# Two-layer trunk: gated FFNs, convolution-attention mixer, memory cross-attention, final RMS norm

A Trainium2 kernel in Tile, and a series of changes to it. Each change is traced through the code, then its result is given.

The kernel keeps the activations in eight [128, 512] tiles `x[j]` and, for each of two layers, runs a gated FFN, a mixer of convolution and causal attention, a cross-attention over `mem`, and a second gated FFN. `Weights` queues every weight block but `wf_raw` in the order of use, loads it by DMA into one of 12 `big` slots, and splits it into high and low float32r halves held in 3 `whi` and 3 `wlo` slots (those of the last four units in `big` slots), two units ahead of `take()`. TensorE accumulates three products per block into eight PSUM banks, while ScalarE and VectorE empty the banks into the 56 `t` slots. Most small parameters arrive through `load_small()` in `grow`, which `small()` transposes once into `gcol` during the first FFN. Accesses to the same bytes are ordered as the code lists them, and a slot passes on when the accesses of its earlier tile have finished.

## The inputs

The reference program's inputs, by name, type and shape:

~~~text
x: float32 [1, 512, 1024]
mem: float32 [1, 256, 1024]
g_ffn1: float32 [2, 1024]
w_ffn1_gu: float32 [2, 1024, 5632]
w_ffn1_down: float32 [2, 2816, 1024]
g_mix: float32 [2, 1024]
w_mix_in: float32 [2, 1024, 3080]
w_conv: float32 [2, 3, 512]
b_f: float32 [2, 8]
g_conv_out: float32 [2, 512]
g_att_out: float32 [2, 512]
w_mix_out: float32 [2, 1024, 1024]
g_xattn: float32 [2, 1024]
g_mem: float32 [2, 1024]
w_xq: float32 [2, 1024, 1024]
w_xkv: float32 [2, 1024, 2048]
w_xo: float32 [2, 1024, 1024]
g_ffn2: float32 [2, 1024]
w_ffn2_gu: float32 [2, 1024, 5632]
w_ffn2_down: float32 [2, 2816, 1024]
g_final: float32 [1024]
~~~

## The kernel

This version passes the check below.

~~~python
from contextlib import ExitStack
import concourse.bass as bass
import concourse.tile as tile
from concourse import mybir
from concourse._compat import with_exitstack
F32 = mybir.dt.float32
F32R = mybir.dt.float32r
AF = mybir.ActivationFunctionType
ALU = mybir.AluOpType
AX = mybir.AxisListType
PSUM = bass.MemoryType.PSUM
P = 128
D = 1024
S = 512
NM = 256
DEPTH = 2
DFF = 2816
KD = D // P
CW = 512
NT = S // P
NH = 8
NXH = 4
EPS = 1e-6
CHUNKS = (256, 512, 512, 512, 512, 512)
C_ID, C_ONE, C_MASK, C_COEF = 0, 128, 256, 768
N_COEF = 12
N_CONST = C_COEF + N_COEF
BIG_BUFS = 12
UNIT_BUFS = 3
AHEAD = 2
T_BUFS = 56
class Weights:
    def __init__(self, nc, big_pool, unit_pool):
        self.nc, self.big_pool, self.unit_pool = nc, big_pool, unit_pool
        self.raws, self.units, self.limits = [], [], []
        self.loaded = self.freed = self.split = self.taken = 0
        self.tiles, self.ready = {}, {}
        self.limit, self.slow = 0, 0
    def big(self, shape, dt=F32):
        return self.big_pool.tile(
            list(shape), dt, name="big", tag="big", padded_shape=[P, 1024 // shape[2] , shape[2]]
        )
    def raw(self, w, k0, nk, *cols):
        limit = self.limit
        if self.slow:
            self.slow -= 1
            limit = min(limit, self.limits[-1])
        self.limits.append(limit)
        self.raws.append((w, k0, nk, cols))
        return len(self.raws) - 1
    def unit(self, r, pre=None, after=None, keep=False):
        self.units.append((r, pre, after or (lambda: self.free(r)), keep))
    def block(self, w, k0, nk, *cols):
        self.unit(self.raw(w, k0, nk, *cols))
    def quads(self, w, c0, n):
        r, tmp = {}, {}
        def raw(q, h):
            r[q, h] = self.raw(w, 2 * h + (4 if q[0] == "2" else 0), 2, (c0 + (DFF if q[1] == "2" else 0), n))
        def tt(out, a, b, op):
            self.nc.vector.tensor_tensor(out=out, in0=a, in1=b, op=op)
            return out
        def block(q, h):
            return self.tiles[r[q, h]]
        def keep():
            pass
        def t3(h):
            tmp[h] = self.big((P, 2, n))
            return tt(tmp[h], block("22", h), block("12", h), ALU.subtract)
        def t2(h):
            return tt(tmp[h], tmp[h], block("11", h), ALU.add)
        def t1(h):
            return tt(block("11", h), block("12", h), block("11", h), ALU.subtract)
        def t4(h):
            return tt(block("21", h), block("21", h), tmp.pop(h), ALU.subtract)
        def freeing(*qs):
            return lambda: [self.free(r[q]) for q in qs]
        def product(i):
            for h in range(2):
                if i == 1:
                    raw("11", h)
                    self.unit(r["11", h], None, keep)
                elif i == 7:
                    raw("22", h)
                    raw("12", h)
                    self.unit(None, lambda h=h: t3(h), keep)
                elif i == 2:
                    raw("21", h)
                    self.unit(r["21", h], None, keep)
                elif i == 6:
                    self.unit(None, lambda h=h: t2(h), keep)
                elif i == 5:
                    self.unit(None, lambda h=h: t1(h), freeing(("11", h), ("12", h)))
                elif i == 4:
                    self.unit(None, lambda h=h: t4(h), freeing(("21", h)))
                else:
                    self.unit(r["22", h], None, freeing(("22", h)))
        return product
    def free(self, r):
        del self.tiles[r]
        self.freed += 1
        self.load()
    def load(self, most=None):
        while self.loaded < len(self.raws) and self.loaded - self.freed < self.limits[self.loaded]:
            if most is not None and self.loaded >= most:
                break
            w, k0, nk, cols = self.raws[self.loaded]
            t = self.big((P, nk, sum(n for _, n in cols)))
            at = 0
            for c0, n in cols:
                self.nc.sync.dma_start(
                    out=t[:, :, at : at + n],
                    in_=w[k0 * P : (k0 + nk) * P, c0 : c0 + n].rearrange("(k p) c -> p k c", p=P),
                )
                at += n
            self.tiles[self.loaded] = t
            self.loaded += 1
    def prefetch(self, n=AHEAD):
        while self.split < len(self.units) and self.split < self.taken + n:
            r, pre, after, keep = self.units[self.split]
            src = pre() if pre else self.tiles[r]
            if keep:
                hi, lo = (self.big(src.shape, F32R) for _ in range(2))
            else:
                k, m = src.shape[1:]
                hi, lo = (
                    self.unit_pool.tile([P, k, m], F32R, name=e, tag=e, padded_shape=[P, 1024 // m, m])
                    for e in ("whi", "wlo")
                )
            self.nc.scalar.copy(out=hi, in_=src)
            self.nc.vector.tensor_tensor(out=lo, in0=src, in1=hi.bitcast(F32), op=ALU.subtract)
            self.ready[self.split] = (hi, lo)
            self.split += 1
            after()
    def take(self):
        self.prefetch(1)
        u = self.ready.pop(self.taken)
        self.taken += 1
        self.prefetch()
        return u
@with_exitstack
def trunk(ctx, tc, a, consts, out):
    nc = tc.nc
    cpool = ctx.enter_context(tc.tile_pool(name="cpool", bufs=1))
    big_pool = ctx.enter_context(tc.tile_pool(name="big", bufs=BIG_BUFS))
    unit_pool = ctx.enter_context(tc.tile_pool(name="unit", bufs=UNIT_BUFS))
    tpool = ctx.enter_context(tc.tile_pool(name="t", bufs=T_BUFS))
    spool = ctx.enter_context(tc.tile_pool(name="small", bufs=8))
    pspool = ctx.enter_context(tc.tile_pool(name="ps", bufs=8, space=PSUM))
    def T(dt=F32, shape=(P, 512)):
        return tpool.tile(list(shape), dt, name="t", tag="t")
    def SM(n):
        return spool.tile([P, n], F32, name="s", tag="s", padded_shape=[P, 8])
    def PS():
        return pspool.tile([P, 512], F32, name="ps", tag="ps")
    mm = nc.tensor.matmul
    def mm3(ps, lhs, rhs, first, last):
        pairs = ((lhs[0], rhs[0]), (lhs[0], rhs[1]), (lhs[1], rhs[0]))
        for i, (x, y) in enumerate(pairs):
            mm(ps, x, y, start=first and i == 0, stop=last and i == 2)
    def split(src, shape=(P, 512), n=None):
        hi, lo = T(F32R, shape), T(F32R, shape)
        h, l = (hi, lo) if n is None else (hi[:, :n], lo[:, :n])
        nc.scalar.copy(out=h, in_=src)
        nc.vector.tensor_tensor(out=l, in0=src, in1=h.bitcast(F32), op=ALU.subtract)
        return hi, lo
    def split_scaled(src, col, shape=(P, 512), hi=None, lo=None):
        if hi is None:
            hi, lo = T(F32R, shape), T(F32R, shape)
        nc.scalar.activation(out=hi, in_=src, func=AF.Copy, scale=col)
        nc.vector.scalar_tensor_tensor(
            out=lo, in0=src, scalar=col, in1=hi.bitcast(F32), op0=ALU.mult, op1=ALU.subtract
        )
        return hi, lo
    cst = cpool.tile([P, N_CONST], F32, name="cst")
    nc.sync.dma_start(out=cst[:, :C_MASK], in_=consts[:, :C_MASK])
    ident = cst[:, C_ID : C_ID + P]
    ones = cst[:, C_ONE : C_ONE + P]
    def coef(i, n=1):
        return cst[:, C_COEF + i : C_COEF + i + n]
    warm = cpool.tile([1, 1], F32, name="warm")
    nc.vector.memset(warm, 0.0)
    nc.scalar.activation(out=warm, in_=warm, func=AF.Silu)
    names = ("g_ffn1", "g_mix", "g_xattn", "g_mem", "g_ffn2")
    grow = cpool.tile([P, P], F32, name="grow")
    nc.vector.memset(grow, 0.0)
    gcol = cpool.tile([P, P], F32, name="gcol")
    grow1 = cpool.tile([16, P], F32, name="grow1")
    nc.scalar.dma_start(out=grow1, in_=a["g_ffn1"].rearrange("l (j p) -> (l j) p", p=P))
    bf_row = cpool.tile([1, DEPTH * NH], F32, name="bf_row")
    def load_small():
        for i, n in enumerate(names):
            if i:
                nc.sync.dma_start(
                    out=grow[16 * i : 16 * i + 16, :], in_=a[n].rearrange("l (j p) -> (l j) p", p=P)
                )
        nc.sync.dma_start(
            out=grow[88:96, :], in_=a["g_conv_out"].rearrange("l (j p) -> (l j) p", p=P)
        )
        nc.sync.dma_start(
            out=grow[96:104, :], in_=a["g_att_out"].rearrange("l (j p) -> (l j) p", p=P)
        )
        nc.sync.dma_start(
            out=grow[104:128, :], in_=a["w_conv"].rearrange("l k (j p) -> (l k j) p", p=P)
        )
        nc.sync.dma_start(out=bf_row, in_=a["b_f"].rearrange("(o l) h -> o (l h)", o=1))
        nc.sync.dma_start(out=cst[:, C_MASK:], in_=consts[:, C_MASK:])
    xin = {}
    def load_x(h):
        for u in range(2):
            both = big_pool.tile([P, 2, 512], F32, name="big", tag="big")
            nc.sync.dma_start(
                out=both,
                in_=a["x"][0, u * 256 : (u + 1) * 256, h * 512 : (h + 1) * 512].rearrange(
                    "(t p) c -> p t c", p=P
                ),
            )
            for t in range(2):
                xin[2 * u + t, h] = both[:, t, :]
    load_x(0)
    W = Weights(nc, big_pool, unit_pool)
    for l in range(DEPTH):
        for which in (1, 2):
            gu, dn = a[f"w_ffn{which}_gu"][l], a[f"w_ffn{which}_down"][l]
            if which == 2:
                w_in, w_out = a["w_mix_in"][l], a["w_mix_out"][l]
                W.limit = 4
                for k in range(4):
                    W.block(w_in, 2 * k, 2, (2560, 512))
                for kind, i in MIX:
                    W.block(w_in, 0, KD, (MIX_COL[kind] + P * i, P))
                for c in range(KD):
                    W.block(a["w_xkv"][l], 0, KD, (P * c, P))
                for c in range(KD):
                    W.block(w_out, 0, KD, (P * c, P))
                for c in range(2):
                    for k in range(4):
                        W.block(a["w_xkv"][l], 2 * k, 2, (D + 512 * c, 512))
                W.limit = BIG_BUFS - 4
                for n in ("w_xq", "w_xo"):
                    for c in range(KD):
                        W.block(a[n][l], 0, KD, (P * c, P))
                W.slow = 10
            W.limit = BIG_BUFS - 2
            product = {}
            for op, c, i in ffn_plan():
                c0 = sum(CHUNKS[:c])
                if op == "plain":
                    W.block(gu, 2 * i, 2, (c0, 256), (DFF + c0, 256))
                elif op == "product":
                    if c not in product:
                        product[c] = W.quads(gu, c0, CHUNKS[c])
                    product[c](i)
                elif op == "down" and l == DEPTH - 1 and which == 2 and c == len(CHUNKS) - 1:
                    W.limit = 4
                    W.unit(W.raw(dn, c0 // P + 2 * (i % 2), 2, (512 * (i // 2), 512)), keep=True)
                elif op == "down":
                    W.block(dn, c0 // P, CHUNKS[c] // P, (256 * i, 256))
    W.load(2)
    load_x(1)
    W.load()
    load_small()
    gps = PS()
    nc.tensor.transpose(gps[:, :16], grow1, ident[:16, :16])
    nc.vector.tensor_copy(out=gcol[:, :16], in_=gps[:, :16])
    def small():
        ps = PS()
        nc.tensor.transpose(ps[:, :P], grow, ident)
        nc.vector.tensor_copy(out=gcol[:, 16:], in_=ps[:, 16:P])
        for l in range(DEPTH):
            for q in range(8):
                nc.vector.tensor_copy(
                    out=bf_rep[:, l, q], in_=bf_v[:, l, :].unsqueeze(2).broadcast_to([1, NH, 2])
                )
        for l in range(DEPTH):
            mm(
                ps[:, P + l : P + l + 1], bf_rep[:, l].rearrange("o q h d -> o (q h d)"),
                ones[0:1, 0:1], start=True, stop=True,
            )
        nc.vector.tensor_copy(out=bf_col, in_=ps[:, P : P + DEPTH])
    def gain(n, l, j):
        return gcol[:, 16 * names.index(n) + 8 * l + j :][:, :1]
    def col(i):
        return gcol[:, i : i + 1]
    bf_rep = cpool.tile([1, DEPTH, 8, NH, 2], F32, name="bf_rep")
    bf_v = bf_row.rearrange("o (l h) -> o l h", l=DEPTH)
    bf_col = cpool.tile([P, DEPTH], F32, name="bf_col")
    mhalf = cpool.tile([P, NT], F32, name="mhalf")
    nc.vector.memset(mhalf, -0.5)
    class Norm:
        def __init__(self, width):
            self.width, self.acc = width, None
        def add(self, src):
            sq = T()
            nc.scalar.activation(out=sq, in_=src, func=AF.Square)
            if self.acc is None:
                self.acc = sq
            else:
                nc.vector.tensor_add(out=self.acc, in0=self.acc, in1=sq)
        def column(self):
            ps = PS()
            for t in range(NT):
                nc.tensor.transpose(
                    ps[:, t * P : (t + 1) * P], self.acc[:, t * P : (t + 1) * P], ident
                )
            v = SM(NT)
            nc.vector.tensor_reduce(
                out=v, in_=ps.rearrange("p (t f) -> p t f", t=NT), axis=AX.X, op=ALU.add
            )
            nc.vector.tensor_scalar(
                out=v, in0=v, scalar1=1.0 / self.width, scalar2=EPS, op0=ALU.mult, op1=ALU.add
            )
            self.r = SM(NT)
            nc.gpsimd.tensor_tensor(out=self.r, in0=v, in1=mhalf, op=ALU.pow)
            self.acc = None
        def spread(self):
            ps = PS()
            for t in range(NT):
                nc.tensor.transpose(
                    ps[:, t * P : (t + 1) * P], self.r[:, t : t + 1].broadcast_to([P, P]), ident
                )
            self.rb = T()
            nc.scalar.copy(out=self.rb, in_=ps)
    class Normed:
        def __init__(self, g):
            self.g, self.norm, self.h = g, Norm(D), [None] * KD
        def add(self, j):
            self.h[j] = split_scaled(x[j], self.g(j))
            self.norm.add(x[j])
    def normed(n, l):
        return Normed(lambda j: gain(n, l, j))
    def project(ps, w, h, c0=0, ks=None, nk=KD, first=None, last=None, n=512):
        ks = range(nk) if ks is None else ks
        for k in ks:
            mm3(
                ps[:, :n], [u[:, k, c0 : c0 + P] for u in w], [u[:, :n] for u in h[k]],
                first=(k == 0) if first is None else first and k == ks[0],
                last=(k == nk - 1) if last is None else last and k == ks[-1],
            )
    class FfnNormed:
        def __init__(self, g):
            self.g, self.norm = g, Norm(D)
            self.f, self.h, self.s, self.made = {}, {}, {}, {}
        def add(self, j):
            f = self.f[j] = T()
            nc.scalar.activation(out=f, in_=x[j], func=AF.Copy, scale=self.g(j))
            self.h[j] = split(f)
            self.norm.add(x[j])
        def part(self, i, k):
            if i in (1, 2, 4):
                half = slice(256, 512) if i == 4 else slice(0, 256)
                return [e[:, half] for e in self.h[k if i == 1 else k + 4]]
            return [e[:, k % 2, :] for e in self.made[i, k // 2]]
        def prepare(self, i):
            for k in range(4):
                a, b = self.f[k], self.f.get(k + 4)
                if i == 7:
                    s = self.s[k] = T()
                    o = s[:, :256]
                    nc.vector.tensor_sub(out=o, in0=a[:, :256], in1=a[:, 256:])
                elif i == 6:
                    s = self.s[k]
                    o = s[:, 256:]
                    nc.vector.tensor_add(out=s[:, :256], in0=a[:, 256:], in1=b[:, 256:])
                    nc.vector.tensor_sub(out=o, in0=s[:, :256], in1=a[:, :256])
                elif i == 5:
                    o = self.s[k][:, :256]
                else:
                    o = self.s.pop(k)[:, 256:]
                    nc.vector.tensor_sub(out=o, in0=b[:, :256], in1=o)
                    del self.f[k], self.f[k + 4]
                if k % 2 == 0:
                    self.made[i, k // 2] = T(F32R, (P, 2, 256)), T(F32R, (P, 2, 256))
                hi, lo = self.part(i, k)
                nc.scalar.copy(out=hi, in_=o)
                nc.vector.tensor_tensor(out=lo, in0=o, in1=hi.bitcast(F32), op=ALU.subtract)
    def ffn_normed(n, l):
        return FfnNormed(lambda j: gain(n, l, j))
    def swiglu_half(n, after=None, early=None):
        s, act, turned, banks = {}, {}, {}, []
        def product(c, i):
            m = CHUNKS[c]
            bank = [PS()[:, :m] for _ in range(2)]
            for h in range(2):
                w = W.take()
                for k in range(2):
                    for e in range(2):
                        mm3(
                            bank[e], [z[:, e * P : (e + 1) * P] for z in n.part(i, 2 * h + k)],
                            [z[:, k, :] for z in w], h == k == 0, h == k == 1,
                        )
            if c == 1 and i == 1:
                n.prepare(3)
            r = n.norm.r
            for e in range(2):
                ps = bank[e]
                if i in (1, 7):
                    s[i, e] = T()[:, :m]
                    nc.scalar.copy(out=s[i, e], in_=ps)
                elif i == 2:
                    act[c, e] = g = T()[:, :m]
                    nc.vector.tensor_add(out=g, in0=ps, in1=s[1, e])
                    nc.scalar.activation(out=g, in_=g, func=AF.Silu, scale=r[:, e : e + 1])
                elif i == 6:
                    v = s[1, e]
                    nc.vector.tensor_add(out=v, in0=ps, in1=v)
                    nc.vector.tensor_add(out=s[7, e], in0=v, in1=s[7, e])
                elif i == 5:
                    s[5, e] = T()[:, :m]
                    nc.vector.tensor_add(out=s[5, e], in0=ps, in1=s[7, e])
                    nc.vector.tensor_add(out=s[1, e], in0=ps, in1=s[1, e])
                elif i == 4:
                    act[c, 2 + e] = g = s.pop((7, e))
                    nc.vector.tensor_add(out=g, in0=ps, in1=g)
                    nc.scalar.activation(out=g, in_=g, func=AF.Silu, scale=r[:, 2 + e : 3 + e])
                    nc.vector.scalar_tensor_tensor(
                        out=g, in0=s.pop((5, e)), scalar=r[:, 2 + e : 3 + e], in1=g,
                        op0=ALU.mult, op1=ALU.mult,
                    )
                else:
                    v, g = s.pop((1, e)), act[c, e]
                    nc.vector.tensor_add(out=v, in0=ps, in1=v)
                    nc.vector.scalar_tensor_tensor(
                        out=g, in0=v, scalar=r[:, e : e + 1], in1=g, op0=ALU.mult, op1=ALU.mult
                    )
        def plain(i):
            if not i:
                banks.extend(PS() for _ in range(NT))
            w = W.take()
            if early and i == 1:
                early()
            for k in range(2):
                for t in range(NT):
                    mm3(
                        banks[t], [z[:, t * P : (t + 1) * P] for z in n.h[2 * i + k]],
                        [z[:, k, :] for z in w], i == k == 0, i == 3 and k == 1,
                    )
            if i == 2:
                n.norm.column()
            if i:
                n.prepare({1: 7, 2: 6, 3: 5}[i])
            if i == 3:
                r = n.norm.r
                for t in range(NT):
                    act[0, t] = g = T()[:, :256]
                    nc.scalar.activation(out=g, in_=banks[t][:, :256], func=AF.Silu, scale=r[:, t : t + 1])
                    nc.vector.scalar_tensor_tensor(
                        out=g, in0=banks[t][:, 256:], scalar=r[:, t : t + 1], in1=g,
                        op0=ALU.mult, op1=ALU.mult,
                    )
                banks.clear()
        def turn(c):
            g = [act.pop((c, t)) for t in range(NT)]
            turned[c] = []
            for f in range(CHUNKS[c] // P):
                ps = PS()
                for t in range(NT):
                    nc.tensor.transpose(ps[:, t * P : (t + 1) * P], g[t][:, f * P : (f + 1) * P], ident)
                turned[c].append(split(ps))
        def down(c, i):
            nk = CHUNKS[c] // P
            w = W.take()
            for e in range(2):
                j = 2 * i + e
                ps = PS()
                project(ps, w, turned[c], c0=e * P, nk=nk)
                nc.vector.scalar_tensor_tensor(
                    out=x[j], in0=ps, scalar=0.5, in1=x[j], op0=ALU.mult, op1=ALU.add
                )
                if c == len(CHUNKS) - 1:
                    after.add(j)
            if i == 3:
                del turned[c]
        def leave(c):
            xs, gfin = {}, [T(), T()]
            for h in range(2):
                g = a["g_final"][h * 512 : (h + 1) * 512].rearrange("(o d) -> o d", o=1)
                nc.sync.dma_start(out=gfin[h], in_=g.broadcast_to([P, 512]))
            for h in range(2):
                for t in range(NT):
                    ps = PS()
                    for j in range(4):
                        nc.tensor.transpose(
                            ps[:, j * P : (j + 1) * P], x[4 * h + j][:, t * P : (t + 1) * P], ident
                        )
                    xs[t, h] = T()
                    nc.scalar.copy(out=xs[t, h], in_=ps)
            turn(c)
            w = [W.take() for _ in range(4)]
            for t in range(NT):
                ss, v, r = SM(2), SM(1), SM(1)
                for h in range(2):
                    ps, o = PS(), xs[t, h]
                    for k in range(4):
                        mm3(
                            ps, [e[:, t * P : (t + 1) * P] for e in turned[c][k]],
                            [e[:, k % 2, :] for e in w[2 * h + k // 2]], k == 0, k == 3,
                        )
                    nc.vector.scalar_tensor_tensor(
                        out=o, in0=ps, scalar=0.5, in1=o, op0=ALU.mult, op1=ALU.add
                    )
                    sq = T()
                    nc.scalar.activation(out=sq, in_=o, func=AF.Square, accum_out=ss[:, h : h + 1])
                nc.vector.tensor_add(out=v, in0=ss[:, 0:1], in1=ss[:, 1:2])
                nc.vector.tensor_scalar(
                    out=v, in0=v, scalar1=1.0 / D, scalar2=EPS, op0=ALU.mult, op1=ALU.add
                )
                nc.gpsimd.tensor_tensor(out=r, in0=v, in1=mhalf[:, 0:1], op=ALU.pow)
                for h in range(2):
                    o = xs.pop((t, h))
                    nc.vector.scalar_tensor_tensor(
                        out=o, in0=o, scalar=r, in1=gfin[h],
                        op0=ALU.mult, op1=ALU.mult,
                    )
                    nc.sync.dma_start(
                        out=out[0, t * P : (t + 1) * P, h * 512 : (h + 1) * 512], in_=o
                    )
        for op, c, i in ffn_plan():
            if after is None and c == len(CHUNKS) - 1 and op != "product":
                if op == "turn":
                    leave(c)
                continue
            if op == "plain":
                plain(i)
            elif op == "product":
                product(c, i)
            elif op == "turn":
                turn(c)
                if early and c == 2:
                    small()
            else:
                down(c, i)
        n.h.clear()
        n.made.clear()
    class Conv:
        def __init__(self, l, n):
            self.l, self.n, self.norm, self.y = l, n, Norm(CW), []
            self.rb2 = T()
            nc.scalar.activation(out=self.rb2, in_=n.norm.rb, func=AF.Square)
        def step(self, kind, i):
            ps = PS()
            project(ps, W.take(), self.n.h)
            t = T()
            if kind == "zc":
                nc.vector.tensor_mul(out=t, in0=ps, in1=self.rb2)
                self.c = t
                return
            if kind == "zb":
                nc.vector.tensor_mul(out=t, in0=ps, in1=self.n.norm.rb)
                nc.vector.tensor_mul(out=t, in0=t, in1=self.u)
                self.norm.add(t)
                self.y.append(t)
                return
            nc.vector.tensor_mul(out=t, in0=ps, in1=self.c)
            self.u = o = T()
            tap = [col(104 + 12 * self.l + 4 * k + i) for k in range(3)]
            nc.scalar.activation(out=o, in_=t, func=AF.Copy, scale=tap[2])
            for s, w in ((1, tap[1]), (2, tap[0])):
                nc.vector.scalar_tensor_tensor(
                    out=o[:, s:], in0=t[:, : 512 - s], scalar=w, in1=o[:, s:], op0=ALU.mult, op1=ALU.add
                )
    def scaled(y, norm, base):
        for i, t in enumerate(y):
            nc.vector.scalar_tensor_tensor(
                out=t, in0=t, scalar=col(base + i), in1=norm.rb, op0=ALU.mult, op1=ALU.mult
            )
            yield split(t)
    def forget_bias(l, n, ps, q):
        z, ab = T(), T()
        nc.vector.tensor_mul(out=z, in0=ps, in1=n.norm.rb)
        bf = bf_col[:, l : l + 1]
        nc.vector.tensor_scalar(out=z, in0=z, scalar1=bf, scalar2=None, op0=ALU.add)
        nc.vector.scalar_tensor_tensor(out=ab, in0=z, scalar=-1.0, in1=z, op0=ALU.mult, op1=ALU.min)
        nc.vector.tensor_scalar(out=z, in0=z, scalar1=0.0, scalar2=None, op0=ALU.min)
        nc.scalar.activation(out=ab, in_=ab, func=AF.Exp)
        nc.scalar.activation(out=ab, in_=ab, func=AF.Ln, bias=1.0)
        nc.vector.tensor_sub(out=z, in0=z, in1=ab)
        c = T()
        nc.vector.memset(ab, 1.0)
        nc.vector.tensor_tensor_scan(out=c, data0=ab, data1=z, initial=0.0, op0=ALU.mult, op1=ALU.add)
        hi = T(F32R)
        nc.scalar.copy(out=hi, in_=c)
        nc.vector.tensor_scalar(out=c, in0=c, scalar1=coef(0), scalar2=None, op0=ALU.mult)
        nc.vector.scalar_tensor_tensor(
            out=c, in0=hi.bitcast(F32), scalar=coef(1), in1=c, op0=ALU.mult, op1=ALU.add
        )
        for b in (0, 64):
            r = slice(64 - b, 128 - b)
            nc.vector.tensor_scalar(
                out=q[b][r, 1, :], in0=c[r, :], scalar1=coef(2)[r], scalar2=coef(3)[r],
                op0=ALU.mult, op1=ALU.add,
            )
        nc.vector.tensor_scalar(
            out=c, in0=c, scalar1=coef(4), scalar2=coef(5), op0=ALU.mult, op1=ALU.add
        )
        return c
    def by_size(a, b, c):
        return [a[:, :P], b[:, : 2 * P], a[:, P:], c]
    def pair():
        both = W.big((P, 2, 512), F32R)
        return both[:, 0, :], both[:, 1, :]
    def mixer(l, n, after):
        wf_raw = spool.tile([P, KD, NH], F32, name="wf_raw", tag="wf_raw", bufs=1)
        nc.sync.dma_start(
            out=wf_raw, in_=a["w_mix_in"][l][:, 3072:3080].rearrange("(k p) c -> p k c", p=P)
        )
        pv = [PS() for _ in range(NT)]
        for c in range(4):
            w = W.take()
            for k2 in range(2):
                kk = 2 * c + k2
                for t in range(NT):
                    mm3(
                        pv[t], [e[:, t * P : (t + 1) * P] for e in n.h[kk]], [e[:, k2, :] for e in w],
                        kk == 0, kk == KD - 1,
                    )
        n.norm.column()
        wf2 = spool.tile([P, KD, NH, 2], F32, name="wf2", tag="wf2", bufs=1)
        nc.vector.tensor_copy(out=wf2, in_=wf_raw.unsqueeze(3).broadcast_to([P, KD, NH, 2]))
        wf = [unit_pool.tile([P, KD, P], F32R, name=f"w{e}", tag=f"w{e}") for e in ("hi", "lo")]
        rep = wf2.rearrange("p k h d -> p k (h d)").unsqueeze(2).broadcast_to([P, KD, 8, 16])
        w4 = [e.rearrange("p k (q c) -> p k q c", q=8) for e in wf]
        nc.scalar.copy(out=w4[0], in_=rep)
        nc.vector.tensor_tensor(out=w4[1], in0=rep, in1=w4[0].bitcast(F32), op=ALU.subtract)
        pf = PS()
        project(pf, wf, n.h)
        n.norm.spread()
        v = []
        for t in range(NT):
            both = W.big((P, 8, 128), F32R)
            hi, lo = both[:, :, :64], both[:, :, 64:]
            split_scaled(
                pv[t].rearrange("p (h d) -> p h d", h=NH), n.norm.r[:, t : t + 1], hi=hi, lo=lo
            )
            v.append(both)
        conv = Conv(l, n)
        q, k = ({b: W.big((P, 2, 512), F32R) for b in (0, 64)} for _ in range(2))
        wsm, wt = {}, {}
        y = [None] * 4
        norm = Norm(CW)
        c = []
        def head_rows(kind, p):
            ps = PS()
            project(ps, W.take(), n.h)
            t = T()
            nc.vector.scalar_tensor_tensor(
                out=t, in0=ps, scalar=64 ** -0.5 if kind == "q" else 1.0, in1=n.norm.rb,
                op0=ALU.mult, op1=ALU.mult,
            )
            if kind == "k" and p == 0:
                c.append(forget_bias(l, n, pf, q))
            for b in (0, 64):
                r, o = slice(b, b + 64), slice(64 - b, 128 - b)
                if kind == "q":
                    nc.scalar.copy(
                        out=q[b][r, :, :], in_=t[r, :].unsqueeze(1).broadcast_to([64, 2, 512])
                    )
                    nc.vector.tensor_tensor(
                        out=q[b][o, 0, :], in0=t[r, :], in1=q[b][r, 0, :].bitcast(F32), op=ALU.subtract
                    )
                else:
                    hi = k[b][r, 0, :]
                    nc.scalar.copy(out=hi, in_=t[r, :])
                    nc.vector.tensor_tensor(
                        out=k[b][r, 1, :], in0=t[r, :], in1=hi.bitcast(F32), op=ALU.subtract
                    )
                    nc.scalar.copy(out=k[b][o, 0, :], in_=t[r, :])
                    nc.scalar.activation(
                        out=k[b][o, 1, :], in_=c[0][o, :], func=AF.Copy, scale=coef(6 + p)[o]
                    )
        def scores(h):
            b = 64 * (h % 2)
            den, inv = SM(NT), SM(NT)
            w, pss = by_size(T(), T(), T()), by_size(PS(), PS(), PS())
            for t in range(NT):
                m = (t + 1) * P
                ts_, o, ps = slice(t * P, m), w[t], pss[t]
                for e in range(2):
                    mm(ps, q[b][:, e, ts_], k[b][:, e, :m], start=not e, stop=e == 1)
                neg = SM(1)
                nc.vector.tensor_tensor_reduce(
                    out=o, in0=ps, in1=cst[:, C_MASK + 512 - m : C_MASK + 512],
                    scale=-1.0, scalar=3.0e38, op0=ALU.add, op1=ALU.min, accum_out=neg,
                )
                nc.scalar.activation(
                    out=o, in_=o, func=AF.Exp, bias=neg, scale=-1.0, accum_out=den[:, t : t + 1]
                )
            nc.vector.reciprocal(out=inv, in_=den)
            for t in range(NT):
                nc.gpsimd.tensor_tensor(
                    out=w[t], in0=w[t], in1=inv[:, t : t + 1].broadcast_to([P, (t + 1) * P]), op=ALU.mult
                )
            wsm[h] = w
        def turn(h):
            w = wsm.pop(h)
            his, los, pss = ([f() for _ in range(3)] for f in (lambda: T(F32R), lambda: T(F32R), PS))
            for kt, ps in enumerate(by_size(*pss)[::-1]):
                for t in range(kt, NT):
                    nc.tensor.transpose(
                        ps[:, (t - kt) * P : (t - kt + 1) * P],
                        w[t][:, kt * P : (kt + 1) * P], ident,
                    )
            for i, m in ((2, 512), (1, 256), (0, 512)):
                hi, lo, ps = his[i][:, :m], los[i][:, :m], pss[i][:, :m]
                nc.scalar.copy(out=hi, in_=ps)
                nc.vector.tensor_tensor(out=lo, in0=ps, in1=hi.bitcast(F32), op=ALU.subtract)
            wt[h] = list(zip(by_size(*his)[::-1], by_size(*los)[::-1]))
        def weigh(h):
            p, b = h // 2, 64 * (h % 2)
            w = wt.pop(h)
            ps = PS()
            for kt in range(NT):
                for e in range(2):
                    mm(
                        ps[:, kt * P :], v[kt][:, h, :], w[kt][e],
                        start=kt == e == 0, stop=kt == NT - 1 and e == 1,
                    )
            if not b:
                y[p] = T()
            o = y[p][b : b + 64, :]
            nc.scalar.copy(out=o, in_=ps[64:, :])
            nc.vector.tensor_add(out=o, in0=ps[:64, :], in1=o)
            if b:
                norm.add(y[p])
        jobs = list(MIX)
        def job(n):
            for _ in range(n):
                kind, i = jobs.pop(0)
                (head_rows if kind in "qk" else conv.step)(kind, i)
        job(MIX_FIRST)
        for h in range(NH + 2):
            if h < NH:
                scores(h)
            job(MIX_STEP[h])
            if h >= 2:
                weigh(h - 2)
            if 1 <= h <= NH:
                turn(h - 1)
            if h == 4:
                memory_load()
            if h == 6:
                memory_norm()
            if h == 8:
                m = memory(l)
        n.h = None
        conv.norm.column()
        kT = memory_keys(m, 0, 2)
        conv.norm.spread()
        norm.column()
        kT += memory_keys(m, 2, 2)
        norm.spread()
        yc = list(scaled(conv.y, conv.norm, 88 + 4 * l))
        kT += memory_keys(m, 4, 2)
        ya = list(scaled(y, norm, 96 + 4 * l))
        kT += memory_keys(m, 6, 2)
        y = yc + ya
        for j in range(KD):
            ps = PS()
            project(ps, W.take(), y)
            nc.vector.tensor_add(out=x[j], in0=ps, in1=x[j])
            after.add(j)
        return kT, memory_values(m)
    mem_in = {}
    def memory_load():
        for t in range(2):
            for h in range(2):
                mem_in[t, h] = T()
                nc.sync.dma_start(
                    out=mem_in[t, h], in_=a["mem"][0, t * P : (t + 1) * P, h * 512 : (h + 1) * 512]
                )
    def memory_norm():
        for t in range(2):
            ss = SM(2)
            for h in range(2):
                sq = T()
                nc.scalar.activation(
                    out=sq, in_=mem_in[t, h], func=AF.Square, accum_out=ss[:, h : h + 1]
                )
            v, r = SM(1), SM(1)
            nc.vector.tensor_add(out=v, in0=ss[:, 0:1], in1=ss[:, 1:2])
            nc.vector.tensor_scalar(
                out=v, in0=v, scalar1=1.0 / D, scalar2=EPS, op0=ALU.mult, op1=ALU.add
            )
            nc.gpsimd.tensor_tensor(out=r, in0=v, in1=mhalf[:, 0:1], op=ALU.pow)
            for h in range(2):
                nc.vector.tensor_scalar(
                    out=mem_in[t, h], in0=mem_in[t, h], scalar1=r, scalar2=None, op0=ALU.mult
                )
    def memory(l):
        m = []
        for jj in range(4):
            ps = PS()
            for e in range(2):
                j = 2 * jj + e
                for t in range(2):
                    nc.tensor.transpose(
                        ps[:, (2 * e + t) * P : (2 * e + t + 1) * P],
                        mem_in[t, j // 4][:, (j % 4) * P : (j % 4 + 1) * P], ident,
                    )
            hi, lo = (e.rearrange("p (e m) -> p e m", e=2) for e in pair())
            for e in range(2):
                split_scaled(
                    ps[:, e * NM : (e + 1) * NM], gain("g_mem", l, 2 * jj + e),
                    hi=hi[:, e, :], lo=lo[:, e, :],
                )
                m.append((hi[:, e, :], lo[:, e, :]))
        mem_in.clear()
        return m
    def memory_keys(m, j0, nj):
        kT = []
        for jj in range(j0 // 2, (j0 + nj) // 2):
            hi, lo = T(F32R, (P, 2, NM)), T(F32R, (P, 2, NM))
            for e in range(2):
                ps = PS()
                project(ps, W.take(), m, n=NM)
                nc.scalar.copy(out=hi[:, e, :], in_=ps[:, :NM])
                nc.vector.tensor_tensor(
                    out=lo[:, e, :], in0=ps[:, :NM], in1=hi[:, e, :].bitcast(F32), op=ALU.subtract
                )
                kT.append((hi[:, e, :], lo[:, e, :]))
        return kT
    def memory_values(m):
        v = [[None, None], [None, None]]
        for c in range(2):
            pv = [PS(), PS()]
            for kc in range(4):
                w = W.take()
                for t in range(2):
                    for k2 in range(2):
                        kk = 2 * kc + k2
                        mm3(
                            pv[t], [e[:, t * P : (t + 1) * P] for e in m[kk]], [e[:, k2, :] for e in w],
                            kk == 0, kk == KD - 1,
                        )
            for t in range(2):
                v[t][c] = split(pv[t])
        return v
    def cross_attention(l, n, kT, v, after):
        q = [None] * KD
        o = [None] * KD
        pq = []
        def query(j):
            ps = PS()
            project(ps, W.take(), n.h)
            if j == 0:
                n.norm.column()
            if j == 1:
                n.norm.spread()
            pq.append((j, ps))
            while pq and j >= 1:
                i, ps = pq.pop(0)
                t = T()
                nc.vector.scalar_tensor_tensor(
                    out=t, in0=ps, scalar=256 ** -0.5, in1=n.norm.rb, op0=ALU.mult, op1=ALU.mult
                )
                q[i] = hi, lo = pair()
                nc.scalar.copy(out=hi, in_=t)
                nc.vector.tensor_tensor(out=lo, in0=t, in1=hi.bitcast(F32), op=ALU.subtract)
        def scores(h):
            den, neg = SM(NT), SM(NT)
            out = []
            for tt in range(2):
                ps = PS()
                p3 = ps.rearrange("p (t m) -> p t m", t=2)
                for e in range(2):
                    t = 2 * tt + e
                    for d in range(2):
                        j = 2 * h + d
                        mm3(
                            p3[:, e, :], [z[:, t * P : (t + 1) * P] for z in q[j]], kT[j], d == 0, d == 1
                        )
                nc.vector.tensor_reduce(
                    out=neg[:, 2 * tt : 2 * tt + 2], in_=p3, axis=AX.X, op=ALU.max, negate=True
                )
                w = T(shape=(P, 2, NM))
                for e in range(2):
                    t = 2 * tt + e
                    nc.scalar.activation(
                        out=w[:, e, :], in_=p3[:, e, :], func=AF.Exp, bias=neg[:, t : t + 1],
                        accum_out=den[:, t : t + 1],
                    )
                out.append(w)
            inv = SM(NT)
            nc.vector.reciprocal(out=inv, in_=den)
            for tt in range(2):
                nc.gpsimd.tensor_tensor(
                    out=out[tt], in0=out[tt],
                    in1=inv[:, 2 * tt : 2 * tt + 2].unsqueeze(2).broadcast_to([P, 2, NM]), op=ALU.mult,
                )
            return out
        def turn(w):
            out = []
            for mt in range(2):
                ps = PS()
                for t in range(NT):
                    nc.tensor.transpose(
                        ps[:, t * P : (t + 1) * P], w[t // 2][:, t % 2, mt * P : (mt + 1) * P], ident
                    )
                out.append(split(ps))
            return out
        def weigh(h, w):
            for d in range(2):
                c0 = (h % 2) * 256 + d * P
                ps = PS()
                for mt in range(2):
                    mm3(ps, [e[:, c0 : c0 + P] for e in v[mt][h // 2]], w[mt], mt == 0, mt == 1)
                o[2 * h + d] = split(ps)
        ws, wt = {}, {}
        for h in range(NXH):
            query(2 * h)
            if h >= 2:
                weigh(h - 2, wt.pop(h - 2))
            if h >= 1:
                ws[h - 1] = scores(h - 1)
            query(2 * h + 1)
            if h >= 1:
                wt[h - 1] = turn(ws.pop(h - 1))
        n.h = None
        ws[3] = scores(3)
        weigh(2, wt.pop(2))
        pss = [PS() for _ in range(2)]
        ww = [W.take() for _ in range(2)]
        project(pss[0], ww[0], o, ks=range(0, 6), first=True, last=False)
        wt[3] = turn(ws.pop(3))
        project(pss[1], ww[1], o, ks=range(0, 6), first=True, last=False)
        weigh(3, wt.pop(3))
        def done(j, ps):
            nc.vector.tensor_add(out=x[j], in0=ps, in1=x[j])
            after.add(j)
        ps2, w2 = PS(), W.take()
        project(ps2, w2, o, ks=range(0, 6), first=True, last=False)
        for i in range(2):
            project(pss[i], ww[i], o, ks=range(6, 8), first=False, last=True)
            done(i, pss[i])
        project(ps2, w2, o, ks=range(6, 8), first=False, last=True)
        done(2, ps2)
        for j in range(3, KD):
            ps = PS()
            project(ps, W.take(), o)
            done(j, ps)
    x = [cpool.tile([P, 512], F32, name=f"x{j}") for j in range(KD)]
    n = ffn_normed("g_ffn1", 0)
    def bring(js):
        for j in js:
            ps = PS()
            for t in range(NT):
                nc.tensor.transpose(
                    ps[:, t * P : (t + 1) * P], xin[t, j // 4][:, (j % 4) * P : (j % 4 + 1) * P], ident
                )
            nc.vector.tensor_copy(out=x[j], in_=ps)
            n.add(j)
    def second():
        bring(range(4, KD))
        xin.clear()
    bring(range(4))
    W.prefetch()
    early = second
    for l in range(DEPTH):
        n2 = normed("g_mix", l)
        swiglu_half(n, n2, early)
        early = None
        n3 = normed("g_xattn", l)
        kv = mixer(l, n2, n3)
        n4 = ffn_normed("g_ffn2", l)
        cross_attention(l, n3, *kv, n4)
        if l == DEPTH - 1:
            swiglu_half(n4)
        else:
            n = ffn_normed("g_ffn1", l + 1)
            swiglu_half(n4, n)
MIX_COL = {"q": 1536, "k": 2048, "zc": 512, "zv": 1024, "zb": 0}
_CONV = [(n, i) for i in range(4) for n in ("zc", "zv", "zb")]
_HEADS = [[("q", p), ("k", p)] for p in range(4)]
MIX = (
    _HEADS[0] + _CONV[:4] + _HEADS[1] + _CONV[4:6] + _HEADS[2] + _CONV[6:8] + _HEADS[3] + _CONV[8:]
)
MIX_FIRST = 5
MIX_STEP = [1, 3, 1, 3, 1, 3, 1, 1, 1, 0]
def ffn_plan():
    out, last = [("plain", 0, i) for i in range(4)], len(CHUNKS) - 1
    for c in range(1, len(CHUNKS)):
        d = [("down", c - 1, i) for i in range(4)]
        p = {i: ("product", c, i) for i in range(1, 8)}
        t = ("turn", c - 1, 0)
        out += [p[1], t, p[7], d[0], p[2], d[1], p[6], d[2], p[5], p[4], p[3], d[3]]
    out += [("turn", last, 0)] + [("down", last, i) for i in range(4)]
    return out
_INS = [
    "x", "mem", "g_ffn1", "w_ffn1_gu", "w_ffn1_down", "g_mix", "w_mix_in", "w_conv", "b_f",
    "g_conv_out", "g_att_out", "w_mix_out", "g_xattn", "g_mem", "w_xq", "w_xkv", "w_xo",
    "g_ffn2", "w_ffn2_gu", "w_ffn2_down", "g_final",
]
def _constants():
    import numpy as np
    c = np.zeros((P, N_CONST), np.float32)
    i = np.arange(P)
    c[:, C_ID : C_ID + P] = np.eye(P)
    c[:, C_ONE : C_ONE + P] = 1.0
    c[:, C_MASK + 384 : C_MASK + 512] = np.where(i[None, :] > i[:, None], -3.0e38, 0.0)
    odd, block, head = i % 2, (i // 16) % 4, (i % 16) // 2
    k = C_COEF
    c[:, k] = odd
    c[:, k + 1] = np.where(odd, -1.0, 1.0)
    c[:, k + 2] = block == 0
    c[:, k + 3] = block == 1
    c[:, k + 4] = -1.0 * (block == 1)
    c[:, k + 5] = block == 0
    for p in range(4):
        c[:, k + 6 + p] = head == 2 * p + (i < 64)
    return c
def kernel(**inputs):
    import numpy as np
    import concourse.bacc as bacc
    from concourse.bass_utils import run_bass_kernel_spmd
    nc = bacc.Bacc("TRN2", target_bir_lowering=False, num_devices=1)
    arrays, aps = {}, {}
    for name in _INS:
        v = np.ascontiguousarray(inputs[name])
        arrays[f"in_{name}"] = v
        aps[name] = nc.dram_tensor(
            f"in_{name}", v.shape, mybir.dt.from_np(v.dtype), kind="ExternalInput"
        ).ap()
    arrays["in_consts"] = _constants()
    consts = nc.dram_tensor("in_consts", (P, N_CONST), F32, kind="ExternalInput").ap()
    out = nc.dram_tensor("out_0", (1, S, D), F32, kind="ExternalOutput").ap()
    with tile.TileContext(nc) as tc:
        trunk(tc, aps, consts, out)
    r = run_bass_kernel_spmd(nc, [arrays], core_ids=[0])
    return r.results[0]["out_0"]
~~~

## The check

Each version is built for the chip and then run in the instruction-level simulator with its race detector on. The run must end, and the outputs must be finite and agree with the reference within bounds. A version can fail by a data race (a PSUM bank conflict among them), a semaphore race, a deadlock, NaN or inf, wrong values, a read of memory that it has not written, or a refusal by the build. The simulator fills memory that was never written with NaN and refuses most reads of bytes that still belong to an earlier tile. Tile gives a tile its slot at its first write; tiles of one tag take their slots in the order in which the code first writes them, while other ready work may be reordered; a deadlock over slots is found when the kernel is built.

## Change 1, to the kernel above

~~~diff
--- before.py
+++ after.py
@@ -177,12 +177,8 @@
     ones = cst[:, C_ONE : C_ONE + P]
     def coef(i, n=1):
         return cst[:, C_COEF + i : C_COEF + i + n]
-    warm = cpool.tile([1, 1], F32, name="warm")
-    nc.vector.memset(warm, 0.0)
-    nc.scalar.activation(out=warm, in_=warm, func=AF.Silu)
     names = ("g_ffn1", "g_mix", "g_xattn", "g_mem", "g_ffn2")
     grow = cpool.tile([P, P], F32, name="grow")
-    nc.vector.memset(grow, 0.0)
     gcol = cpool.tile([P, P], F32, name="gcol")
     grow1 = cpool.tile([16, P], F32, name="grow1")
     nc.scalar.dma_start(out=grow1, in_=a["g_ffn1"].rearrange("l (j p) -> (l j) p", p=P))
@@ -190,20 +186,21 @@
     def load_small():
         for i, n in enumerate(names):
             if i:
-                nc.sync.dma_start(
+                nc.scalar.dma_start(
                     out=grow[16 * i : 16 * i + 16, :], in_=a[n].rearrange("l (j p) -> (l j) p", p=P)
                 )
-        nc.sync.dma_start(
+        nc.scalar.dma_start(out=grow[80:88, :], in_=a["g_final"].rearrange("(j p) -> j p", p=P))
+        nc.scalar.dma_start(
             out=grow[88:96, :], in_=a["g_conv_out"].rearrange("l (j p) -> (l j) p", p=P)
         )
-        nc.sync.dma_start(
+        nc.scalar.dma_start(
             out=grow[96:104, :], in_=a["g_att_out"].rearrange("l (j p) -> (l j) p", p=P)
         )
-        nc.sync.dma_start(
+        nc.scalar.dma_start(
             out=grow[104:128, :], in_=a["w_conv"].rearrange("l k (j p) -> (l k j) p", p=P)
         )
-        nc.sync.dma_start(out=bf_row, in_=a["b_f"].rearrange("(o l) h -> o (l h)", o=1))
-        nc.sync.dma_start(out=cst[:, C_MASK:], in_=consts[:, C_MASK:])
+        nc.scalar.dma_start(out=bf_row, in_=a["b_f"].rearrange("(o l) h -> o (l h)", o=1))
+        nc.scalar.dma_start(out=cst[:, C_MASK:], in_=consts[:, C_MASK:])
     xin = {}
     def load_x(h):
         for u in range(2):
~~~

The change drops the `warm` activation and the zero fill of `grow`, issues the DMAs of `load_small` from the scalar queue, and adds a load of `g_final` into `grow[80:88, :]`. Two things are to be checked: whether every row of `grow` that `small()` transposes has been written, and whether `bf_row` and `cst[:, C_MASK:]` are still filled before their first readers.

The DMAs of `load_small()` write rows 16:80 of `grow` (four names of 16 rows), 80:88 (`g_final`, 1024 values as 8 rows), 88:96, 96:104 and 104:128. Rows 0:16 have no writer. `nc.tensor.transpose(ps[:, :P], grow, ident)` reads all 128 rows and puts row r in column r. With row r in column r, the NaN of rows 0:16 stays in columns 0:16. The copy into `gcol[:, 16:]` reads `ps[:, 16:P]`, 112 columns that all come from loaded rows, and `gcol[:, :16]` comes from `grow1`.

`load_small()` is still called after `W.load()` and before `bring(range(4))`. `bf_row` is first read in `small()`, after `turn(2)` of the first FFN; `cst[:, C_MASK:]` is first read in `mixer`. Each reader waits for the DMA that wrote its bytes, whichever queue issued it. `warm` was a 1 by 1 tile that only its own lines touched. Both places hold.

Verdict: it passes the check.

Result: the version passed the check.

## Change 2, to the kernel above

This one passes the check and is taken as given; a later change starts from it.

~~~diff
--- before.py
+++ after.py
@@ -937,6 +937,44 @@
             ps = PS()
             project(ps, W.take(), o)
             done(j, ps)
+    class Final:
+        def __init__(self):
+            self.norm = Norm(D)
+            self.out = [T() for _ in range(2 * NT)]
+            self.held = []
+        def add(self, j):
+            self.norm.add(x[j])
+            xg = T()
+            nc.scalar.activation(out=xg, in_=x[j], func=AF.Copy, scale=col(80 + j))
+            self.turn()
+            self.held.append((j, xg))
+        def turn(self):
+            if not self.held:
+                return
+            j, xg = self.held.pop()
+            ps = PS()
+            for t in range(NT):
+                nc.tensor.transpose(ps[:, t * P : (t + 1) * P], xg[:, t * P : (t + 1) * P], ident)
+            for t in range(NT):
+                dst = self.out[2 * t + j // 4][:, (j % 4) * P : (j % 4 + 1) * P]
+                if t % 2:
+                    nc.vector.tensor_copy(out=dst, in_=ps[:, t * P : (t + 1) * P])
+                else:
+                    nc.scalar.copy(out=dst, in_=ps[:, t * P : (t + 1) * P])
+        def finish(self):
+            self.norm.column()
+            self.turn()
+            for t in range(NT):
+                for h in range(2):
+                    o = self.out[2 * t + h]
+                    r = self.norm.r[:, t : t + 1]
+                    if h:
+                        nc.vector.tensor_scalar(out=o, in0=o, scalar1=r, scalar2=None, op0=ALU.mult)
+                    else:
+                        nc.scalar.activation(out=o, in_=o, func=AF.Copy, scale=r)
+                    nc.sync.dma_start(
+                        out=out[0, t * P : (t + 1) * P, h * 512 : (h + 1) * 512], in_=o
+                    )
     x = [cpool.tile([P, 512], F32, name=f"x{j}") for j in range(KD)]
     n = ffn_normed("g_ffn1", 0)
     def bring(js):
@@ -951,6 +989,8 @@
     def second():
         bring(range(4, KD))
         xin.clear()
+        load_small()
+    nc.vector.memset(grow, 0.0)
     bring(range(4))
     W.prefetch()
     early = second
~~~

## Change 3, to the kernel above

~~~diff
--- before.py
+++ after.py
@@ -121,9 +121,9 @@
             if keep:
                 hi, lo = (self.big(src.shape, F32R) for _ in range(2))
             else:
-                k, m = src.shape[1:]
+                k, n = src.shape[1:]
                 hi, lo = (
-                    self.unit_pool.tile([P, k, m], F32R, name=e, tag=e, padded_shape=[P, 1024 // m, m])
+                    self.unit_pool.tile([P, k, n], F32R, name=e, tag=e, padded_shape=[P, 1024 // n, n])
                     for e in ("whi", "wlo")
                 )
             self.nc.scalar.copy(out=hi, in_=src)
@@ -182,7 +182,6 @@
     nc.scalar.activation(out=warm, in_=warm, func=AF.Silu)
     names = ("g_ffn1", "g_mix", "g_xattn", "g_mem", "g_ffn2")
     grow = cpool.tile([P, P], F32, name="grow")
-    nc.vector.memset(grow, 0.0)
     gcol = cpool.tile([P, P], F32, name="gcol")
     grow1 = cpool.tile([16, P], F32, name="grow1")
     nc.scalar.dma_start(out=grow1, in_=a["g_ffn1"].rearrange("l (j p) -> (l j) p", p=P))
@@ -951,6 +950,7 @@
     def second():
         bring(range(4, KD))
         xin.clear()
+    nc.vector.memset(grow, 0.0)
     bring(range(4))
     W.prefetch()
     early = second
~~~

The change renames the local `m` to `n` in `Weights.prefetch` and moves the zero fill of `grow` from before `load_small()` to just before `bring(range(4))`. Two things are to be checked: whether the loop bound `self.taken + n` keeps the look-ahead within what `UNIT_BUFS` allows, and whether `grow` holds the loaded rows when `small()` transposes it.

`k, n = src.shape[1:]` rebinds the `n` that `self.split < self.taken + n` tests. Unit 0 is [P, 2, 512], so `n` goes from 2 to 512; FFN units give 512 or 256, and [P, 8, 128] units give 128. With `taken` at 0, the first `W.prefetch()` writes units 0 to 127 against `UNIT_BUFS = 3`.

Units 0 to 97 (the FFN) and 98 to 101 (the `pv` blocks) drain through their matmuls. Units 102, 103 and 104 then hold the three `whi` slots, and 105 waits for one. The matmuls of 102 write a `PS()` tile that follows `pf`; `pf` is first written by `project(pf, wf, n.h)`; `wf` needs a `whi` slot after units 105 to 127. So 102 waits for `pf`, `pf` for `wf`, `wf` for 105, and 105 for 102. Behind it the raws of 105 to 116 fill the 12 `big` slots, and the first layer's `wf2` is never released.

The moved memset is a second fault, since it clears `grow` after `load_small()`; the build stops before any value exists.

Verdict: it deadlocks.

Result: the version deadlocked.

~~~text
DeadlockException: Deadlock detected!
Tile wf2_12900 (needed by I-12901, InstTensorCopy from kernel.py::617) is waiting for a slot of tag 'wf2' (without tag= or offset=, a tile's tag is its name) of pool 'small' (bufs=1); all of that tag's slots are held by wf2_3286.
Tile whi_807 (needed by I-809, InstTensorCopy from kernel.py::129) is waiting for a slot of tag 'whi' (without tag= or offset=, a tile's tag is its name) of pool 'unit' (bufs=3); all of that tag's slots are held by whi_789, whi_795, whi_801.
Tile big_859 (needed by I-860, InstDMACopy from kernel.py::110) is waiting for a slot of tag 'big' (without tag= or offset=, a tile's tag is its name) of pool 'big' (bufs=12); all of that tag's slots are held by big_787, big_793, big_799, big_805, big_811, big_817, big_823, big_829, big_835, big_841, big_847, big_853.
[cut]
~~~

## Change 4, on top of change 2

~~~diff
--- before.py
+++ after.py
@@ -48,8 +48,8 @@
         self.limits.append(limit)
         self.raws.append((w, k0, nk, cols))
         return len(self.raws) - 1
-    def unit(self, r, pre=None, after=None, keep=False):
-        self.units.append((r, pre, after or (lambda: self.free(r)), keep))
+    def unit(self, r, pre=None, after=None):
+        self.units.append((r, pre, after or (lambda: self.free(r))))
     def block(self, w, k0, nk, *cols):
         self.unit(self.raw(w, k0, nk, *cols))
     def quads(self, w, c0, n):
@@ -116,16 +116,12 @@
             self.loaded += 1
     def prefetch(self, n=AHEAD):
         while self.split < len(self.units) and self.split < self.taken + n:
-            r, pre, after, keep = self.units[self.split]
+            r, pre, after = self.units[self.split]
             src = pre() if pre else self.tiles[r]
-            if keep:
-                hi, lo = (self.big(src.shape, F32R) for _ in range(2))
-            else:
-                k, m = src.shape[1:]
-                hi, lo = (
-                    self.unit_pool.tile([P, k, m], F32R, name=e, tag=e, padded_shape=[P, 1024 // m, m])
-                    for e in ("whi", "wlo")
-                )
+            hi, lo = (
+                self.unit_pool.tile(list(src.shape), F32R, name=e, tag=e, padded_shape=[P, 1024 // src.shape[2], src.shape[2]])
+                for e in ("whi", "wlo")
+            )
             self.nc.scalar.copy(out=hi, in_=src)
             self.nc.vector.tensor_tensor(out=lo, in0=src, in1=hi.bitcast(F32), op=ALU.subtract)
             self.ready[self.split] = (hi, lo)
@@ -177,12 +173,8 @@
     ones = cst[:, C_ONE : C_ONE + P]
     def coef(i, n=1):
         return cst[:, C_COEF + i : C_COEF + i + n]
-    warm = cpool.tile([1, 1], F32, name="warm")
-    nc.vector.memset(warm, 0.0)
-    nc.scalar.activation(out=warm, in_=warm, func=AF.Silu)
     names = ("g_ffn1", "g_mix", "g_xattn", "g_mem", "g_ffn2")
     grow = cpool.tile([P, P], F32, name="grow")
-    nc.vector.memset(grow, 0.0)
     gcol = cpool.tile([P, P], F32, name="gcol")
     grow1 = cpool.tile([16, P], F32, name="grow1")
     nc.scalar.dma_start(out=grow1, in_=a["g_ffn1"].rearrange("l (j p) -> (l j) p", p=P))
@@ -190,20 +182,21 @@
     def load_small():
         for i, n in enumerate(names):
             if i:
-                nc.sync.dma_start(
+                nc.scalar.dma_start(
                     out=grow[16 * i : 16 * i + 16, :], in_=a[n].rearrange("l (j p) -> (l j) p", p=P)
                 )
-        nc.sync.dma_start(
+        nc.scalar.dma_start(out=grow[80:88, :], in_=a["g_final"].rearrange("(j p) -> j p", p=P))
+        nc.scalar.dma_start(
             out=grow[88:96, :], in_=a["g_conv_out"].rearrange("l (j p) -> (l j) p", p=P)
         )
-        nc.sync.dma_start(
+        nc.scalar.dma_start(
             out=grow[96:104, :], in_=a["g_att_out"].rearrange("l (j p) -> (l j) p", p=P)
         )
-        nc.sync.dma_start(
+        nc.scalar.dma_start(
             out=grow[104:128, :], in_=a["w_conv"].rearrange("l k (j p) -> (l k j) p", p=P)
         )
-        nc.sync.dma_start(out=bf_row, in_=a["b_f"].rearrange("(o l) h -> o (l h)", o=1))
-        nc.sync.dma_start(out=cst[:, C_MASK:], in_=consts[:, C_MASK:])
+        nc.scalar.dma_start(out=bf_row, in_=a["b_f"].rearrange("(o l) h -> o (l h)", o=1))
+        nc.scalar.dma_start(out=cst[:, C_MASK:], in_=consts[:, C_MASK:])
     xin = {}
     def load_x(h):
         for u in range(2):
@@ -250,15 +243,11 @@
                     if c not in product:
                         product[c] = W.quads(gu, c0, CHUNKS[c])
                     product[c](i)
-                elif op == "down" and l == DEPTH - 1 and which == 2 and c == len(CHUNKS) - 1:
-                    W.limit = 4
-                    W.unit(W.raw(dn, c0 // P + 2 * (i % 2), 2, (512 * (i // 2), 512)), keep=True)
                 elif op == "down":
                     W.block(dn, c0 // P, CHUNKS[c] // P, (256 * i, 256))
     W.load(2)
     load_x(1)
     W.load()
-    load_small()
     gps = PS()
     nc.tensor.transpose(gps[:, :16], grow1, ident[:16, :16])
     nc.vector.tensor_copy(out=gcol[:, :16], in_=gps[:, :16])
@@ -994,6 +983,7 @@
     bring(range(4))
     W.prefetch()
     early = second
+    final = None
     for l in range(DEPTH):
         n2 = normed("g_mix", l)
         swiglu_half(n, n2, early)
@@ -1003,10 +993,11 @@
         n4 = ffn_normed("g_ffn2", l)
         cross_attention(l, n3, *kv, n4)
         if l == DEPTH - 1:
-            swiglu_half(n4)
+            n = final = Final()
         else:
             n = ffn_normed("g_ffn1", l + 1)
-            swiglu_half(n4, n)
+        swiglu_half(n4, n)
+    final.finish()
 MIX_COL = {"q": 1536, "k": 2048, "zc": 512, "zv": 1024, "zb": 0}
 _CONV = [(n, i) for i in range(4) for n in ("zc", "zv", "zb")]
 _HEADS = [[("q", p), ("k", p)] for p in range(4)]
~~~

The change ends the last layer with `Final` instead of `leave`, removes the `keep` path and `warm`, and runs `load_small()` only in `second()`, on the scalar queue with `g_final` added. Two things are to be checked: whether `grow`, `bf_row` and `cst[:, C_MASK:]` are filled before their readers, and whether `Final`'s `out` tiles are completely written and fit in `T_BUFS` until `finish()`.

`grow` is cleared before `bring(range(4))`. `plain(1)` of the first FFN calls `second()`, whose `load_small()` writes rows 16:128 without a gap, now that `g_final` fills 80:88; rows 0:16 stay zero. `small()` transposes after `turn(2)`, later in the code, so it waits for the memset and all those DMAs. `bf_row` and `cst[:, C_MASK:]` are written in the same call, and their readers, `small()` and `mixer`, follow it. `col(80 + j)` thus yields `g_final`.

The last chunk's four `down` steps take four `W.block` units of 256 columns, and each calls `after.add(j)` twice, for j from 0 to 7. `turn` writes block `j % 4` of `out[2 * t + j // 4]` for four t: 32 blocks for 8 tiles of 4, with j = 7 emptied in `finish()`. A slot is taken at the first write, in the last chunk. Live there are 8 `turned` tiles, `acc`, `sq`, two `xg` and 8 `out`: 20 of `T_BUFS = 56`. `finish()` scales by `norm.r` only after `column()`.

Verdict: it passes the check.

Result: the version passed the check.
